# A change to a kernel

A Trainium2 kernel in raw Bass. Each change is traced through the code before it is run; then its result is given, and at the end why.

## The inputs

From the reference program:

~~~python
D_MODEL = 1024
BATCH = 1
SEQ = 256
DEPTH = 2
CHUNK = 64
EPS = 1e-6
ROPE_BASE = 10000.0
RET_HEADS = 4
RET_DIM = 128
RET_VDIM = 128
ATT_HEADS = 8
ATT_DIM = 64
ATT_LEFT_CHUNKS = 8
REL_CLIP = 128
REL_SIZE = CHUNK - 1 + REL_CLIP + 1
SB_HEADS = 16
SB_DIM = 64
SB_BLOCK = 128
N_EXPERTS = 16
N_GROUPS = 4
TOP_K = 2
D_EXPERT = 512
N_EVEN = (DEPTH + 1) // 2
N_ODD = DEPTH // 2
RET_W = RET_HEADS * RET_DIM
RET_VW = RET_HEADS * RET_VDIM
ATT_W = ATT_HEADS * ATT_DIM
EVEN_IN = 2 * RET_W + 2 * RET_VW + 3 * ATT_W
EVEN_MIX = RET_VW + ATT_W
EVEN_SPLITS = (RET_W, 2 * RET_W, 2 * RET_W + RET_VW, 2 * RET_W + 2 * RET_VW,
               2 * RET_W + 2 * RET_VW + ATT_W, 2 * RET_W + 2 * RET_VW + 2 * ATT_W)
SB_W = SB_HEADS * SB_DIM
ODD_IN = 3 * SB_W
HEAD_DIM = 64
ROPE_DIM = HEAD_DIM // 4
ROPE_THETA = 500000.0
Q_BLOCK = 128
FOX_HEADS = D_MODEL // (2 * HEAD_DIM)
NSA_HEADS = D_MODEL // (2 * HEAD_DIM)
NSA_KV_GROUPS = 2
NSA_HPG = NSA_HEADS // NSA_KV_GROUPS
def setup_inputs(seed=0):
    out = dict(first_inputs(seed))
    for name, value in second_inputs(seed + 1).items():
        if name != "x":
            out[name + "_2"] = value
    return out
def setup_inputs(seed=0):
    import zlib
    import numpy as np
    out = dict(_drawn_inputs(seed))
    spreads = {}
    factors = {'att_q_norm_g': 8.0,
     'att_k_norm_g': 3.837,
     'ev_cmp_pos_k_2': 29.431,
     'ev_cmp_pos_v_2': 4.089,
     'od_lambda_2': 8.0,
     'od_subln_g_2': 64.0,
     'att_rel_bias': 3.241}
    for name, (base, spread) in spreads.items():
        noise = np.random.default_rng([zlib.crc32(name.encode()), seed]).standard_normal(out[name].shape)
        drawn = base * np.exp(spread * noise) if base else spread * noise
        out[name] = __import__('jax').numpy.asarray(drawn.astype(out[name].dtype))
    for name, factor in factors.items():
        out[name] = (out[name] * factor).astype(out[name].dtype)
    return out
~~~

## The kernel

This version passes the check below. Parts that the changes do not touch are left out, as marked.

~~~python
import concourse.bass as bass
from concourse import mybir
from contextlib import ExitStack
import numpy as np
F32 = mybir.dt.float32
F32R = mybir.dt.float32r
I32 = mybir.dt.int32
ALU = mybir.AluOpType
ACT = mybir.ActivationFunctionType
AX = mybir.AxisListType
S, D = 256, 1024
TB = S // 128
KD = D // 128
CHUNK = 64
RET_HEADS, RET_DIM = 4, 128
ATT_HEADS = 8
HD = 64
EXPERTS, GROUPS, PER_GROUP, D_EXP = 16, 4, 4, 512
D_FF = 2816
EVEN_IN, ODD_IN, EV_IN, OD_IN = 3584, 3072, 2848, 3072
# ... lines 21 to 26 left out
NEG = -1.0e30
EPS = 1e-6
# ... lines 29 to 35 stand in the diff
        self.sem, self.at, self.n = sem, at, 0
    def up(self):
        self.n += 1
        return self.sem, 1
    def now(self):
        return self.sem, self.at + self.n
class Plan:
    def __init__(self):
        self.tiles, self.chunks, self.turns, self.splits = [], [], {}, []
# ... lines 45 to 49 left out
    def tile(self, user="pe", split=True):
# ... lines 51 to 54 left out
            t["order"] = self.pe_tiles
# ... lines 56 to 64 left out
    def tiles_of(self, count, **kind):
        return [self.tile(**kind) for _ in range(count)]
    def chunk(self, tile, last, evac):
        if last:
            ready = ("weights_used", self.tiles[tile]["order"] + 1)
        else:
            self.halves += 1
            ready = ("chunk_ready", self.halves)
        self.evac[evac] += 1
        self.chunks.append(dict(q=len(self.chunks), tile=tile, ready=ready, evac=evac, done=self.evac[evac]))
        return len(self.chunks) - 1
    def turn(self, name, items):
        self.turns[name] = (self.n_turns, items)
        self.n_turns += items
def make_plan():
    p = Plan()
    st = {"ada": []}
    def group(name, evac, width=512):
        ts = p.tiles_of(2)
        for t in ts:
            p.tiles[t]["size"] = 4 * width
        st.setdefault(name, []).append((ts, [p.chunk(ts[1], tb == 1, evac) for tb in range(TB)]))
    def proj(name, cols, evac):
        for j in range(-(-cols // 512)):
# ... lines 89 to 95 stand in the diff
        st[f"ffn{l}"] = p.tiles_of(3 * FFN_STEPS)[0]
        p.evac["dve"] += 4
# ... lines 98 to 102 left out
    for l in range(2):
        p.turn(f"mem{l}", KD)
        st[f"kv{l}"] = []
        for _ in range(2):
            ada(1)
            st[f"kv{l}"].append([p.chunk(None, False, "act") for i in range(2)])
    p.turn("a0h1", KD)
    for j in range(7):
# ... lines 111 to 118 stand in the diff
    experts(0)
    p.turn("a1h1", KD)
    for j in range(6):
        group("odd_in", "act")
# ... lines 123 to 142 left out
def build(nc, a, out):
    plan, st = make_plan()
    tiles, chunks, turns = plan.tiles, plan.chunks, plan.turns
    ctx = ExitStack()
    with ctx:
        def sb(name, shape, dt=F32):
            return ctx.enter_context(nc.sbuf_tensor(name, shape, dt))
        def sem(name):
            return ctx.enter_context(nc.semaphore(name))
# ... lines 152 to 155 left out
        X = sb("x_state", [128, TB, D])
        NB = sb("normed", [128, TB, D])
        PR = sb("projected", [128, TB * EVEN_IN])
        QK = sb("qk_features", [128, 16, S])
# ... lines 160 to 165 left out
        MOD = sb("modulation", [128, 2, 48])
        SCL = sb("gain_times_scale", [128, 4, KD])
        ABF = sb("ada_bias_features", [128, 2, 48])
        CF = sb("c_features", [128, KD])
        AG = sb("qk_norm_gains", [128, 3])
# ... lines 171 to 174 left out
        SCR = sb("scratch", [128, 8, 384])
        ST = sb("small", [128, 320])
        VAR = sb("variance", [128, 32])
        ROOT = sb("root", [128, 32])
        RSD = sb("reciprocal_root", [128, 32])
# ... lines 180 to 183 left out
        KEY = sb("slot_key", [128, TB])
        CMB = sb("combine", [128, TB, PER_GROUP])
        FINI = sb("finisher", [128, TB])
        RC = sb("sum_reciprocals", [128, 16])
        SHIFT = sb("row_shifts", [128, 8])
        SUMS = sb("row_sums", [128, 8])
# ... lines 190 to 194 left out
        FLAG = sb("overflow_flag", [128, 2], I32)
        ident, ones = CS[:, 0:128], CS[:, 256:384]
        before = CS[:, 128:256]
        strict = CS[:, 128:512]
        upto = CS[:, 512:640]
        after = CS[:, 640:768]
# ... lines 201 to 210 left out
        bias = AUX[:, :].rearrange("p (h n) -> p h n", h=ATT_HEADS)
        HT = QK[:, 0:8, :]
        MEM_HT = [HT, PR[:, 2048:4096].rearrange("p (k n) -> p k n", k=KD)]
        MEM_WEIGHTS = [x.rearrange("p (k n) -> p k n", k=KD)
                 for x in (AUX[:, 0:2048], SCR[:, :, :].rearrange("p a n -> p (a n)")[:, 0:2048], QK[:, 8:16, :].rearrange("p a b -> p (a b)"), PR[:, 5120:7168])]
        EARLY = QK[:, 8:11, :].rearrange("p a b -> p (a b)")[:, 0:640]
        chunk_mask = EARLY[:, 0:384]
        cos_a = EARLY[:, 384:512].rearrange("p (t n) -> p t n", t=TB)
        sin_a = EARLY[:, 512:640].rearrange("p (t n) -> p t n", t=TB)
        HH, HL = [PARTS[:, 2048 * i:2048 * (i + 1)].rearrange("p (k n) -> p k n", k=KD) for i in range(2)]
        ACC = [GB[:, 2, 512 * i:512 * (i + 1)] for i in range(2)]
        FIRST_ACC = [PR[:, 4096:4608], PR[:, 4608:5120]]
# ... lines 223 to 228 stand in the diff
        high_ready, split_ready = sem("weights_high_ready"), sem("weights_split")
        features_high, features_split = sem("features_high_ready"), sem("features_split")
        feature_turned, ffn_rows = sem("feature_transposed"), sem("ffn_rows_ready")
        weights_used = sem("weights_used")
        chunk_ready = sem("chunk_ready")
        by_name = {"weights_used": weights_used, "chunk_ready": chunk_ready}
        copied = {"act": sem("chunk_taken_by_act"), "dve": sem("chunk_taken_by_dve")}
        ada_summed = sem("ada_summed")
        mod_ready = sem("mod_in_psum")
        mod_taken = sem("mod_taken")
# ... lines 239 to 243 left out
        consts_loaded, more_loaded, late_loaded = sem("consts_loaded"), sem("more_loaded"), sem("late_loaded")
# ... lines 245 to 247 left out
        var_ready, root_ready, normed = sem("variance_ready"), sem("root_ready"), sem("normed")
# ... lines 249 to 252 left out
        values_ready, out_high, out_split = sem("weighted_values"), sem("attention_out_high"), sem("attention_out_split")
# ... lines 254 to 262 stand in the diff
        b0_roped, b1_roped, gates_summed = sem("b0_roped"), sem("b1_roped"), sem("gates_summed")
# ... lines 264 to 291 left out
        YE = PR[:, 0:4096]
        SEL = PR[:, 4096:4352].rearrange("p (t n) -> p t n", t=TB)
# ... lines 294 to 298 left out
        def slot(n):
            return W[:, n % RING, :]
# ... lines 301 to 307 left out
            return ap[:, i * size // 2:(i + 1) * size // 2]
# ... lines 309 to 315 stand in the diff
        STICKS = 8
        STICK_SETS = 3
        minus_upto, minus_ones = SCR[:, 0, 0:128], SCR[:, 0, 128:256]
# ... lines 319 to 415 left out
        CONSTS, MORE, LATE = 16 * 3, 16 * 8, 16 * 3
        block = ctx.enter_context(nc.Block())
        @block.sync
        def _(eng):
# ... lines 420 to 436 left out
            def group(ts, w, lo, width=512):
                for i, n in enumerate(ts):
                    load(n, cols(w, lo, width, 4 * i, 4), 4)
# ... lines 440 to 457 left out
                first_split = tiles[base]["split"]
# ... lines 459 to 472 left out
                    eng.wait_ge(split_ready, 2 * (tiles[base + PASSES * PASS_TILES + SPLITS - 1]["split"] + 1))
# ... lines 474 to 490 left out
                first_split = tiles[base]["split"]
# ... lines 492 to 502 left out
            for l in range(2):
                for i, w in enumerate(("ca_wk_2", "ca_wv_2")):
# ... lines 505 to 511 stand in the diff
            stream("even_out", a["even_w_out"][0], D)
# ... lines 513 to 546 left out
        def _(eng):
# ... lines 548 to 551 left out
            def loaded(n):
                for s in w_loaded[tiles[n]["slot"]]:
                    eng.wait_ge(s, tiles[n]["loaded"])
            def split(n):
                eng.wait_ge(split_ready, 2 * (tiles[n]["split"] + 1))
# ... lines 557 to 571 left out
            def turn(name, source, parts=128):
                first, items = turns[name]
                for i in range(items):
                    x = first + i
                    if x >= 4:
                        eng.wait_ge(turn_taken[x % 2], (x - 4) // 2 + 1)
                    for tb in range(TB):
                        mm = eng.transpose(B[x % 4][:, tb * 128:(tb + 1) * 128], source(i, tb), ident)
                    mm.then_inc(*trn.up())
            def turns_taken(name):
                first, items = turns[name]
                for e in range(2):
                    eng.wait_ge(turn_taken[e], (first + items) // 2)
# ... lines 585 to 606 left out
            def by_feature(source, first=0):
                def fresh(k):
# ... lines 609 to 612 left out
            def by_pair(k):
# ... lines 614 to 621 left out
                return by_feature(of_x, first)
# ... lines 623 to 630 stand in the diff
                    for tb, q in enumerate(qs):
                        if i == 0:
                            bank_free(q)
                        wait = None if fresh is None or tb else lambda k: fresh(4 * i + k)
                        mm = products(B[4 + q % 4][:, 0:n], [(tokens(4 * i + k, tb), (wh[:, k, :], wl[:, k, :]))
                                                             for k in range(4)], start=i == 0, stop=i == 1, fresh=wait)
                        if i == 1:
# ... lines 638 to 664 stand in the diff
                eng.wait_ge(normed, normed_n[0])
                turn(name, lambda i, tb: NB[:, tb, i * 128:(i + 1) * 128])
            def attention(pairs, between=lambda t: None):
                n, u0, o0 = len(pairs.items), pairs.first, pairs.first_out
                nb = len(pairs.out_banks)
                for t in range(n + 2):
# ... lines 671 to 682 left out
                    if t >= 2:
# ... lines 684 to 693 left out
                        for jb in range(TB):
                            to = slice(128, 256) if jb and not pairs.wide else slice(0, 256)
# ... lines 696 to 844 left out
                first_split = tiles[base]["split"]
# ... lines 846 to 868 left out
            def mem_keys(l):
                qs, w = st[f"kv{l}"][0], MEM_WEIGHTS[2 * l + 0]
# ... lines 871 to 873 left out
            def mem_values(l):
                qs, w = st[f"kv{l}"][1], MEM_WEIGHTS[2 * l + 1]
# ... lines 876 to 886 left out
            modulation((2, 3))
            mem_keys(1)
            modulation((2, 3))
            mem_values(1)
# ... lines 891 to 925 stand in the diff
            turn_normed("a0h2")
            turns_taken("a0h2")
# ... lines 928 to 930 left out
            eng.wait_ge(mod_taken, 20)
            P1 = pview(ODD_IN)
            eng.wait_ge(copied["act"], chunks[st["odd_in"][-1][1][-1]]["done"])
            turn("a1qk", lambda i, tb: P1[:, tb, i * 128:(i + 1) * 128])
            turns_taken("a1qk")
            def stick_scores(t, stop):
# ... lines 937 to 939 left out
                for to, keys, asks in ((slice(0, 256), slice(0, 128), slice(0, 256)),
                                       (slice(256, 384), slice(128, 256), slice(128, 256))):
                    for e in range(2):
                        rows = slice(HD * e, HD * (e + 1))
# ... lines 944 to 1058 left out
                s0, f0 = tiles[base]["split"], FFN_STEPS * l
# ... lines 1060 to 1112 left out
        def _(eng):
# ... lines 1114 to 1123 left out
            def splits(end):
                while at_split[0] < end:
                    s = at_split[0]
                    at_split[0] += 1
                    t = tiles[plan.splits[s]]
                    for i in range(2):
                        eng.wait_ge(w_loaded[t["slot"]][i], t["loaded"])
                        if s >= SPLITS and i == 0:
                            eng.wait_ge(weights_used, tiles[plan.splits[s - SPLITS]]["order"] + 1)
                        eng.activation(half_of(high(s), i, t["size"]), half_of(slot(t["n"]), i, t["size"]), ACT.Copy)\
                           .then_inc(high_ready, 1)
# ... lines 1135 to 1139 left out
            def take_turned(name, dst, affine=None, split=False):
                first, items = turns[name]
                for i in range(items):
                    x = first + i
                    if x % 2 == 0:
                        eng.wait_ge(turned, x + 1)
                        if affine is None or affine(i) is None:
                            ins = eng.activation(dst(i), B[x % 4][:, 0:S], ACT.Copy)
                        else:
                            g, s = affine(i)
                            if s is None:
                                ins = eng.activation(dst(i), B[x % 4][:, 0:S], ACT.Copy, scale=g)
                            else:
                                ins = eng.activation(dst(i), B[x % 4][:, 0:S], ACT.Identity, scale=g, bias=s)
                        ins.then_inc(turn_taken[0], 1)
                    if split and i % 2 == 1:
                        high_features(i - 1, 2, (x + 1) // 2)
# ... lines 1157 to 1169 left out
            def take_project(name, dst, end=len(plan.splits)):
                for j, (ts, qs) in enumerate(st[name]):
                    splits(min(end, tiles[ts[1]]["split"] + 3))
                    take_chunks(qs, lambda i: dst(j, i))
# ... lines 1174 to 1180 left out
            def take_root(src, width, count):
                eng.activation(ROOT[:, 0:width], src[:, 0:width], ACT.Sqrt, scale=1.0 / count, bias=EPS_[:, :])\
                   .then_inc(root_ready, 1)
            def root(width, count):
                roots[0] += 1
                eng.wait_ge(var_ready, roots[0])
                take_root(VAR, width, count)
# ... lines 1188 to 1231 left out
                    splits(tiles[ts[1]]["split"] + 3)
# ... lines 1233 to 1379 left out
            eng.wait_ge(squares, sq[0])
# ... lines 1381 to 1388 left out
            eng.wait_ge(squares, sq[0])
# ... lines 1390 to 1393 left out
            splits(tiles[st["even_in"][0][0][0]]["split"] + 2)
# ... lines 1395 to 1415 stand in the diff
            take_turned("a0h2", feature, lambda i: (SCL[:, 1, i:i + 1], MOD[:, 0, 24 + i:25 + i]))
# ... lines 1417 to 1425 left out
            for t in range(STICKS + 3):
                if t < STICKS:
                    eng.wait_ge(stick_scored, t + 1)
                    g = stick_logs_at(t)
                    eng.activation(g, stick_banks(t), ACT.Abs).then_inc(*done.up())
                    eng.wait_ge(*done.now())
                    eng.activation(g, g, ACT.Exp, scale=-1.0).then_inc(*done.up())
# ... lines 1433 to 1478 left out
                s = tiles[st[f"caq{l}"][0]]["split"]
# ... lines 1480 to 1488 left out
                splits(tiles[st[f"caq{l}"][0]]["split"] + 5)
# ... lines 1490 to 1527 left out
                end = tiles[st[f"ffn{l}"] + 3 * FFN_STEPS - 1]["order"] + 1
# ... lines 1529 to 1547 left out
        def _(eng):
# ... lines 1549 to 1551 left out
            def settle():
                eng.wait_ge(*vec.now())
            def await_act():
                told[0] += 1
                eng.wait_ge(told_act, told[0])
            def wide(ap, *shape):
                return ap.to_broadcast(list(shape))
# ... lines 1559 to 1562 left out
            def splits(end):
                while at_split[0] < end:
                    s = at_split[0]
                    at_split[0] += 1
                    n = plan.splits[s]
                    for i in range(2):
                        eng.wait_ge(high_ready, 2 * s + i + 1)
                        low_half(s, n, i, tiles[n]["size"])
# ... lines 1571 to 1574 left out
            def take_turned(name, dst, affine=None, split=False):
                first, items = turns[name]
                for i in range(items):
                    x = first + i
                    if split and i in (3, 5, 7):
                        low_features(i - 3, 2)
                    if x % 2 == 1:
                        eng.wait_ge(turned, x + 1)
                        if affine is None or affine(i) is None:
                            ins = eng.tensor_copy(dst(i), B[x % 4][:, 0:S])
                        else:
                            g, s = affine(i)
                            if s is None:
                                ins = eng.tensor_scalar(dst(i), B[x % 4][:, 0:S], g, None, ALU.mult)
                            else:
                                ins = eng.tensor_scalar(dst(i), B[x % 4][:, 0:S], g, s, ALU.mult, ALU.add)
                        ins.then_inc(turn_taken[1], 1)
                if split:
                    for k in range(max(0, items - 2), items, 2):
                        low_features(k, 2)
            def root(width):
                roots[0] += 1
                eng.wait_ge(root_ready, roots[0])
                eng.reciprocal(RSD[:, 0:width], ROOT[:, 0:width]).then_inc(*vec.up())
                settle()
# ... lines 1600 to 1607 left out
            def project(name, end=len(plan.splits), between=lambda j: None, before=()):
                for j, (ts, _) in enumerate(st[name]):
                    if j in before:
                        ada_steps(KD)
                    splits(min(end, tiles[ts[1]]["split"] + 3))
                    between(j)
            def add_projected(name, gate):
                for j, (ts, qs) in enumerate(st[name]):
                    splits(tiles[ts[1]]["split"] + 3)
# ... lines 1617 to 1678 left out
                splits(tiles[st[name][1][0][1]]["split"] + 3)
# ... lines 1680 to 1682 left out
            def rotate(v, cos, sin, half, tmp):
                x1, x2 = v[..., 0:half], v[..., half:2 * half]
                for dst, x, f in ((tmp[0], x1, cos), (tmp[1], x2, sin), (tmp[2], x1, sin), (tmp[3], x2, cos)):
                    V(dst, x, f, ALU.mult).then_inc(*vec.up())
                settle()
                V(x1, tmp[0], tmp[1], ALU.subtract).then_inc(*vec.up())
                V(x2, tmp[2], tmp[3], ALU.add).then_inc(*vec.up())
                settle()
# ... lines 1691 to 1732 left out
            def differences(ahead):
                n = ATT_HEADS
                for t in range(n + 2):
# ... lines 1736 to 1764 left out
                    if t in ahead:
                        splits(at_split[0] + 1)
# ... lines 1767 to 1807 stand in the diff
            def route(l):
                sc, sel = ST[:, 0:32], ST[:, 32:64]
                v4 = lambda ap: ap.rearrange("p (t g j) -> p t g j", t=TB, g=GROUPS)
                await_act()
                V(sel.rearrange("p (t e) -> p t e", t=TB), sc.rearrange("p (t e) -> p t e", t=TB),
                  wide(RB[:, :].unsqueeze(1), 128, TB, EXPERTS), ALU.add).then_inc(*vec.up())
# ... lines 1814 to 1822 left out
                for tb in range(TB):
                    V(E[tb], E[tb], wide(lower44.unsqueeze(1), 128, 4, 4, 4), ALU.mult).then_inc(*vec.up())
# ... lines 1825 to 2003 left out
            for j in (1, 2, 3):
                ada_take(j, (2, 3))
            splits(tiles[st["even_in"][0][0][0]]["split"] + 2)
# ... lines 2007 to 2072 stand in the diff
            experts(0)
            norm_x()
            take_turned("a1h1", feature, lambda i: (SCL[:, 2, i:i + 1], MOD[:, 1, i:i + 1]), True)
# ... lines 2076 to 2078 left out
            eng.tensor_scalar(minus_upto, before, 1.0, None, ALU.subtract).then_inc(*vec.up())
            eng.tensor_scalar(minus_ones, ones, -1.0, None, ALU.mult).then_inc(*vec.up())
            eng.tensor_copy(stick_ident, ident).then_inc(*vec.up())
            eng.tensor_scalar(stick_mask, strict, 1.0, 2.0 ** 100, ALU.subtract, ALU.mult).then_inc(*vec.up())
            settle()
            eng.memset(FINI[:, :], 0.0).then_inc(stick_consts, 1)
# ... lines 2085 to 2240 left out
                s = tiles[st[f"caq{l}"][0]]["split"]
# ... lines 2242 to 2248 left out
                splits(tiles[st[f"caq{l}"][0]]["split"] + 5)
# ... lines 2250 to 2311 left out
            V(nb, nb, wide(RSD[:, 0:16].unsqueeze(2), 128, 16, 128), ALU.mult).then_inc(b1_mixed, 1)
# ... lines 2313 to 2317 left out
        def _(eng):
            for dst, src in ((AG[:, :], a["qk_gains"]), (GB[:, 0:2, :], a["gate_bias"][0:2].partition_broadcast(128)),
# ... lines 2320 to 2322 left out
                eng.dma_start(dst, src).then_inc(more_loaded, 16)
# ... lines 2324 to 2329 stand in the diff
            for dst, src in ((possel[0:8], a["possel"]), (possel[64:72], a["possel"]),
# ... lines 2331 to 2390 left out
    rows = [g("norm1_g")[0], g("norm2_g")[0], g("norm1_g")[1], g("norm2_g")[1]]
# ... lines 2392 to 2402 left out
    at = np.clip(np.arange(S)[:, None] - np.arange(S)[None, :], -(CHUNK - 1), 128) + CHUNK - 1
# ... lines 2404 to 2420 left out
~~~

## The check

Each version is built for the chip and then run in the instruction-level simulator with its race detector on. The run must end, and the outputs must be finite and agree with the reference within bounds. A version can fail by a data race, a semaphore race, a deadlock, NaN or inf, wrong values, a read of memory that it has not written, or a refusal by the build. The simulator fills memory that was never written with NaN and refuses most reads of bytes that still belong to an earlier tile.

## Change 1, to the kernel above

~~~diff
--- before.py
+++ after.py
@@ -29,7 +29,10 @@
 FFN_STEP = 256
 FFN_STEPS = D_FF // FFN_STEP
 PASSES = GROUPS
-ADA_EVEN, ADA_A0, ADA_ODD, ADA_A1 = 6, 6, 4, 4
+ADA_EVEN, ADA_A0, ADA_ODD, ADA_A1 = 4, 8, 4, 4
+ADA_ON_PE = (9, 10, 12, 14)
+ADA_A0_ORDER = [8, 9, 10, 12, 11, 14, 13, 15]
+EVEN_ORDER = [0, 1, 4, 5, 2, 6, 3]
 PASS_TILES = 6 * PER_GROUP
 class Count:
     def __init__(self, sem, at=0):
@@ -89,7 +92,8 @@
             group(name, evac, min(512, cols - 512 * j))
     def ada(count):
         for _ in range(count):
-            st["ada"].append(p.tiles_of(2, user="ada"))
+            kind = dict(user="pe", split=False) if len(st["ada"]) in ADA_ON_PE else dict(user="ada")
+            st["ada"].append(p.tiles_of(2, **kind))
     def experts(l):
         st[f"moe{l}"] = p.tiles_of(PASSES * PASS_TILES)[0]
     def feed_forward(l):
@@ -111,8 +115,6 @@
         group("even_in", "act")
         if j < ADA_EVEN:
             ada(1)
-    p.turn("a0ret", 8)
-    p.turn("a0att", 8)
     ada(ADA_A0)
     proj("even_out", D, "dve")
     p.turn("a0h2", KD)
@@ -223,6 +225,10 @@
         SCRF = SCR[:, :, :].rearrange("p a n -> p (a n)")
         PS = ctx.enter_context(nc.psum_tensor("banks", [128, 8, 512], F32))
         B = [PS[:, i, :] for i in range(8)]
+        ADA_ON_DVE = [j for j in range(24) if j not in ADA_ON_PE]
+        def ada_sum(j):
+            n = ADA_ON_DVE.index(j)
+            return n, FIRST_ACC[j - 2] if j in (2, 3) else ACC[n % 2]
         def pview(n):
             return PR[:, 0:TB * n].rearrange("p (t n) -> p t n", t=TB)
         w_loaded = [[sem(f"weights_loaded{i}{h}") for h in "ab"] for i in range(RING)]
@@ -254,9 +260,12 @@
         diff_scores, diff_shifted, diff_probs = sem("diff_scores"), sem("diff_shifted"), sem("diff_probs")
         diff_joined, diff_turned, diff_copied = sem("diff_joined"), sem("diff_transposed"), sem("diff_copied")
         diff_values, diff_out, diff_squares = sem("diff_values"), sem("diff_out"), sem("diff_squares")
-        a0_rotated, a0_mixed = sem("a0_rotated"), sem("a0_mixed")
+        a0_turning, a0_rotated, a0_mixed = sem("a0_rotation_products"), sem("a0_rotated"), sem("a0_mixed")
+        bias_raised, bias_ready = sem("bias_raised"), sem("bias_ready")
+        a0_squared, a0_normed = sem("a0_heads_squared"), sem("a0_heads_normed")
+        a0_turned, a0_taken = sem("a0_pairs_transposed"), sem("a0_pairs_taken")
         ret_scores, ret_decayed = sem("retention_scores"), sem("retention_decayed")
-        ret_values, ret_out = sem("retention_values"), sem("retention_out")
+        ret_values, ret_squared = sem("retention_values"), sem("retention_squared")
         stick_consts, stick_scored, stick_log = sem("stick_consts"), sem("stick_scored"), sem("stick_log1p")
         stick_logs, stick_summed, stick_probs = sem("stick_logs"), sem("stick_summed"), sem("stick_probs")
         stick_valued, stick_high, stick_split = sem("stick_valued"), sem("stick_out_high"), sem("stick_out_split")
@@ -309,7 +318,7 @@
         def pair(n, k):
             s = tiles[n]["split"]
             return [ap.rearrange("p (k n) -> p k n", k=k) for ap in (high(s), low(s))]
-        AHEAD = {"b0": (0, 1, 12), "b1": (0, 1, 8)}
+        AHEAD = {"a0": (4, 5), "b0": (0, 1, 12), "b1": (0, 1, 8)}
         PASS_ORDER = [("g", 0), ("u", 0), ("g", 1), ("u", 1), ("d", 0), ("g", 2), ("u", 2), ("d", 1),
                       ("g", 3), ("u", 3), ("d", 2), ("d", 3)]
         PLACE = {x: i for i, x in enumerate(PASS_ORDER)}
@@ -505,7 +514,7 @@
                     ada()
                     eng.dma_start(MEM_WEIGHTS[2 * l + i], cols(a[w][l], 0, 256)).then_inc(kv_loaded[2 * l + i], 16)
             for j in range(7):
-                group(st["even_in"][j][0], a["even_w_in"][0], 512 * j)
+                group(st["even_in"][j][0], a["even_w_in"][0], 512 * EVEN_ORDER[j])
                 if j < ADA_EVEN:
                     ada()
             ada(ADA_A0)
@@ -623,8 +632,10 @@
             def chunk(q, steps, fresh=None):
                 bank_free(q)
                 finish_chunk(products(B[4 + q % 4][:, 0:steps[0][1][0].shape[-1]], steps, fresh=fresh), q)
-            def group(ts, qs, n, fresh):
+            def group(ts, qs, n, fresh, halfway=None):
                 for i, t in enumerate(ts):
+                    if i and halfway is not None:
+                        halfway()
                     split(t)
                     wh, wl = [ap.rearrange("p (k n) -> p k n", k=4) for ap in
                               (high(tiles[t]["split"])[:, 0:4 * n], low(tiles[t]["split"])[:, 0:4 * n])]
@@ -638,27 +649,43 @@
                             finish_chunk(mm, q)
                     if i == 0:
                         mm.then_inc(*used.up())
-            def project(name, width=None, between=lambda j: None, fresh=None):
+            def project(name, width=None, between=lambda j: None, fresh=None, halfway=None):
                 for j, (ts, qs) in enumerate(st[name]):
-                    group(ts, qs, 512 if width is None else min(512, width - 512 * j), None if j else fresh)
+                    group(ts, qs, 512 if width is None else min(512, width - 512 * j), None if j else fresh,
+                          halfway if j == len(st[name]) - 1 else None)
                     between(j)
             ada = [0]
             def modulation(banks):
                 j = ada[0]
                 ada[0] += 1
-                t = tiles[st["ada"][j][1]]
-                eng.wait_ge(ada_summed, 2 * (t["order"] + 1))
                 if j >= len(banks):
                     eng.wait_ge(mod_taken, j - len(banks) + 1)
-                bank = B[banks[j % len(banks)]]
+                modulate(j, banks[j % len(banks)])
+            def modulate(j, bank):
+                t, acc, bank = tiles[st["ada"][j][1]], ada_sum(j)[1], B[bank]
+                eng.wait_ge(ada_summed, 2 * (t["order"] + 1))
                 if (j % 12) // 2 in (2, 5):
-                    mm = eng.matmul(bank[:, :], ones, ACC[j % 2], start=True, stop=True)
+                    mm = eng.matmul(bank[:, :], ones, acc, start=True, stop=True)
                 else:
                     for i in range(4):
-                        acc = FIRST_ACC[j - 2] if j in (2, 3) else ACC[j % 2]
                         mm = eng.matmul(bank[:, i:i + 1], acc[:, i * 128:(i + 1) * 128], ones[:, 0:1],
                                         start=True, stop=True)
                 mm.then_inc(mod_ready, 1)
+            def modulate_a0(x):
+                j, bank = ADA_A0_ORDER[x], 6 + x % 2
+                if x >= 2:
+                    eng.wait_ge(mod_taken, 4 + ADA_EVEN + x - 1)
+                if j not in ADA_ON_PE:
+                    modulate(j, bank)
+                    return
+                for i, t in enumerate(st["ada"][j]):
+                    loaded(t)
+                    w = slot(t).rearrange("p (k n) -> p k n", k=4)
+                    for k in range(4):
+                        at = 4 * i + k
+                        mm = eng.matmul(B[bank][:, :], CF[:, at:at + 1].to_broadcast([128, 128]), w[:, k, :],
+                                        start=at == 0, stop=at == KD - 1)
+                    mm.then_inc(*used.up())
             normed_n = [0]
             def turn_normed(name):
                 normed_n[0] += 1
@@ -891,35 +918,62 @@
             modulation((2, 3))
             eng.wait_ge(mod_taken, 4)
             turn_normed("a0h1")
-            project("even_in", fresh=by_pair, between=lambda j: modulation((2, 3)) if j else None)
-            eng.wait_ge(mod_taken, 4 + ADA_EVEN)
-            eng.wait_ge(more_loaded, MORE)
             P0 = pview(EVEN_IN)
-            eng.wait_ge(a0_rotated, 1)
-            turn("a0ret", lambda i, tb: P0[:, tb, i * 128:(i + 1) * 128])
-            turn("a0att", lambda i, tb: P0[:, tb, 2048 + i * 128:2176 + i * 128])
-            turns_taken("a0att")
-            for h in range(RET_HEADS):
-                if h >= 2:
-                    eng.wait_ge(ret_decayed, h - 1)
-                b, kT, qT = B[h % 2], QK[:, 4 + h, :], QK[:, h, :]
+            def turn_a0(x, at):
+                if x >= 2:
+                    eng.wait_ge(a0_taken, x - 1)
+                for i in range(2):
+                    for tb in range(TB):
+                        mm = eng.transpose(B[x % 2][:, i * S + tb * 128:i * S + (tb + 1) * 128],
+                                           P0[:, tb, at + i * 128:at + (i + 1) * 128], ident)
+                mm.then_inc(a0_turned, 1)
+            def retention_scores(h):
+                b, kT, qT = B[(2, 3, 0, 1)[h]], QK[:, 4 + h, :], QK[:, h, :]
                 eng.matmul(b[:, 0:256], kT[:, 0:128], qT, start=True, stop=True)
                 eng.matmul(b[:, 256:384], kT[:, 128:256], qT[:, 128:256], start=True, stop=True)\
                     .then_inc(ret_scores, 1)
+            def retention_values(h):
+                eng.wait_ge(ret_decayed, (1, 2, 3, 4)[h])
+                if h == 2:
+                    eng.wait_ge(ret_decayed, 4)
+                at = 256 * (h % 2)
+                b, s_, v = B[2 + h // 2], SCR[:, h, :], (lambda jb: P0[:, jb, 1024 + 128 * h:1152 + 128 * h])
+                eng.matmul(b[:, at:at + 128], s_[:, 0:128], v(0), start=True, stop=True)
+                eng.matmul(b[:, at + 128:at + 256], s_[:, 128:256], v(0), start=True, stop=False)
+                eng.matmul(b[:, at + 128:at + 256], s_[:, 256:384], v(1), start=False, stop=True).then_inc(ret_values, 1)
+            def in_even(j):
+                if 1 <= j <= ADA_EVEN:
+                    modulation((2, 3))
+                if j == 4:
+                    eng.wait_ge(a0_rotated, 1)
+                    for x in range(4):
+                        turn_a0(x, 256 * x)
+                if j == 5:
+                    eng.wait_ge(a0_normed, 1)
+                    for x in range(4):
+                        turn_a0(4 + x, 2048 + 256 * x)
+                    eng.wait_ge(mod_taken, 4 + ADA_EVEN)
+                    eng.wait_ge(a0_taken, 4)
+                    for h in range(2):
+                        retention_scores(h)
+            def in_last_group():
+                eng.wait_ge(a0_taken, 8)
+                for h in range(2, RET_HEADS):
+                    retention_scores(h)
+            project("even_in", fresh=by_pair, between=in_even, halfway=in_last_group)
             for h in range(RET_HEADS):
-                eng.wait_ge(ret_decayed, h + 1)
-                if h >= 2:
-                    eng.wait_ge(ret_out, h - 1)
-                b, s_, v = B[2 + h % 2], SCR[:, h, :], (lambda jb: P0[:, jb, 1024 + 128 * h:1152 + 128 * h])
-                eng.matmul(b[:, 0:128], s_[:, 0:128], v(0), start=True, stop=True)
-                eng.matmul(b[:, 128:256], s_[:, 128:256], v(0), start=True, stop=False)
-                eng.matmul(b[:, 128:256], s_[:, 256:384], v(1), start=False, stop=True).then_inc(ret_values, 1)
-            eng.wait_ge(ret_out, 4)
+                retention_values(h)
+            eng.wait_ge(copied["act"], chunks[st["even_in"][5][1][1]]["done"])
+            modulate_a0(0)
+            modulate_a0(1)
             eng.wait_ge(a0_mixed, 1)
             for k in range(RET_HEADS):
                 turn_feature(of_normed, k)
             features_wait(RET_HEADS)
-            attention(Pairs("a0", P0), lambda t: modulation((6, 7)))
+            def in_a0(t):
+                modulate_a0(2 + t)
+            attention(Pairs("a0", P0), in_a0)
+            ada[0] += ADA_A0
             eng.wait_ge(mod_taken, 16)
             eng.wait_ge(out_split, PAIR_OUTS["a0"])
             project("even_out")
@@ -1395,21 +1449,41 @@
             eng.wait_ge(scales_ready, 1)
             take_turned("a0h1", feature, lambda i: (SCL[:, 0, i:i + 1], MOD[:, 0, i:i + 1]), True)
             P0 = pview(EVEN_IN)
-            take_project("even_in", lambda j, tb: P0[:, tb, j * 512:(j + 1) * 512],
-                         tiles[st["even_in"][-1][0][1]]["split"] + 1)
-            root(32, HD)
-            eng.wait_ge(more_loaded, MORE)
-            take_turned("a0ret", lambda i: QK[:, i, :])
-            take_turned("a0att", lambda i: QK[:, 8 + i, :], lambda i: (AG[:, i // 4:i // 4 + 1], None))
+            end = tiles[st["even_in"][-1][0][1]]["split"] + 1
+            def take_a0(x, gain=1.0):
+                eng.wait_ge(a0_turned, x + 1)
+                eng.activation(QK[:, 2 * x:2 * x + 2, :].rearrange("p k n -> p (k n)"), B[x % 2][:, :], ACT.Copy, scale=gain)\
+                    .then_inc(a0_taken, 1)
+            for j, (ts, qs) in enumerate(st["even_in"]):
+                at = 512 * EVEN_ORDER[j]
+                splits(min(end, tiles[ts[1]]["split"] + 3))
+                if j == 4:
+                    root(32, HD)
+                for tb, q in enumerate(qs):
+                    eng.wait_ge(by_name[chunks[q]["ready"][0]], chunks[q]["ready"][1])
+                    if j in (2, 3):
+                        room = (1536, 3072)[j - 2]
+                        eng.activation(P0[:, tb, room:room + 512], B[4 + q % 4][:, :], ACT.Square).then_inc(a0_squared, 1)
+                    eng.activation(P0[:, tb, at:at + 512], B[4 + q % 4][:, :], ACT.Silu if j == 6 else ACT.Copy)\
+                        .then_inc(copied["act"], 1)
+                if j == 4:
+                    for x in range(4):
+                        take_a0(x)
+                if j == 5:
+                    eng.wait_ge(more_loaded, MORE)
+                    eng.wait_ge(bias_ready, 1)
+                    for x in range(4):
+                        take_a0(4 + x, AG[:, x // 2:x // 2 + 1])
             for h in range(RET_HEADS):
                 eng.wait_ge(ret_values, h + 1)
-                eng.activation(NB[:, :, h * 128:(h + 1) * 128], B[2 + h % 2][:, 0:256].rearrange("p (t n) -> p t n", t=TB),
-                               ACT.Copy).then_inc(ret_out, 1)
-            eng.activation(P0[:, :, 1536:2048], P0[:, :, 1536:2048], ACT.Silu).then_inc(*told.up())
-            root(8, RET_DIM)
+                for tb in range(TB):
+                    at = 256 * (h % 2) + 128 * tb
+                    eng.activation(P0[:, tb, 128 * h:128 * (h + 1)], B[2 + h // 2][:, at:at + 128], ACT.Square,
+                                   accum_out=VAR[:, 4 * tb + h:4 * tb + h + 1]).then_inc(ret_squared, 1)
+            eng.wait_ge(ret_squared, TB * RET_HEADS)
+            take_root(VAR, 8, RET_DIM)
             take_features(RET_HEADS)
-            attention(Pairs("a0", P0))
-            splits(at_split[0] + 1)
+            attention(Pairs("a0", P0), AHEAD["a0"])
             take_project("even_out", None)
             norm_x(1)
             eng.wait_ge(scales_ready, 2)
@@ -1767,41 +1841,54 @@
             ada_at = [0]
             def ada_steps(count):
                 for _ in range(count):
-                    j, k = divmod(ada_at[0], KD)
-                    if j == len(st["ada"]):
+                    n, k = divmod(ada_at[0], KD)
+                    if n == len(ADA_ON_DVE):
                         return
                     ada_at[0] += 1
-                    acc, t = FIRST_ACC[j - 2] if j in (2, 3) else ACC[j % 2], tiles[st["ada"][j][k // 4]]
+                    j = ADA_ON_DVE[n]
+                    acc, t = ada_sum(j)[1], tiles[st["ada"][j][k // 4]]
                     w = slot(t["n"]).rearrange("p (k n) -> p k n", k=4)[:, k % 4]
                     if k % 2 == 0:
                         eng.wait_ge(w_loaded[t["slot"]][k % 4 // 2], t["loaded"])
                     if k == 0:
-                        if j >= 4:
-                            eng.wait_ge(mod_ready, j - 1)
+                        if n >= 4:
+                            eng.wait_ge(mod_ready, n - 1)
                         ins = eng.tensor_scalar(acc, w, CF[:, 0:1], None, ALU.mult)
                     else:
                         if k % 2 == 0:
-                            eng.wait_ge(ada_summed, 4 * j + k // 2)
+                            eng.wait_ge(ada_summed, 4 * n + k // 2)
                         else:
                             settle()
                         ins = eng.scalar_tensor_tensor(out=acc, in0=w, scalar=CF[:, k:k + 1], in1=acc, op0=ALU.mult,
                                                        op1=ALU.add)
                     ins.then_inc(*(vec.up() if k % 2 == 0 else (ada_summed, 1)))
-            def ada_take(j, banks):
+            ada_taken = [0]
+            def ada_take(j, banks, room=None):
                 l, i = j // 12, j % 12
                 if j == 16:
                     eng.wait_ge(gates_loaded, 16)
-                eng.wait_ge(mod_ready, j + 1)
-                bank = B[banks[j % len(banks)]]
+                if j in ADA_ON_PE:
+                    eng.wait_ge(weights_used, tiles[st["ada"][j][1]]["order"] + 1)
+                else:
+                    eng.wait_ge(mod_ready, ada_sum(j)[0] + 1)
+                bank, to = B[banks[j % len(banks)]], MOD[:, l, 4 * i:4 * i + 4]
+                ada_taken[0] += 1
                 if i // 2 in (2, 5):
                     g = GB[:, int(i // 2 == 5), (i % 2) * 512:(i % 2 + 1) * 512]
                     V(g, bank[:, :], g, ALU.add).then_inc(mod_taken, 1)
                 else:
-                    V(MOD[:, l, 4 * i:4 * i + 4], bank[:, 0:4], ABF[:, l, 4 * i:4 * i + 4], ALU.add)\
-                        .then_inc(mod_taken, 1)
+                    new = bank[:, 0:4]
+                    if j in ADA_ON_PE:
+                        rows = lambda ap: ap.rearrange("p (i f) -> p i f", i=4)
+                        V(rows(room), rows(bank), wide(ident.unsqueeze(1), 128, 4, 128), ALU.mult).then_inc(*vec.up())
+                        settle()
+                        eng.tensor_reduce(to, rows(room), AX.X, ALU.add).then_inc(*vec.up())
+                        settle()
+                        new = to
+                    V(to, new, ABF[:, l, 4 * i:4 * i + 4], ALU.add).then_inc(mod_taken, 1)
                 if i in (3, 9):
                     n = 2 * l + i // 6
-                    eng.wait_ge(mod_taken, j + 1)
+                    eng.wait_ge(mod_taken, ada_taken[0])
                     at = 8 + 24 * (i // 6)
                     eng.scalar_tensor_tensor(out=SCL[:, n, :], in0=MOD[:, l, at:at + 8], scalar=1.0, in1=GM[:, n, :],
                                              op0=ALU.add, op1=ALU.mult).then_inc(scales_ready, 1)
@@ -2007,66 +2094,50 @@
             eng.wait_ge(scales_ready, 1)
             take_turned("a0h1", feature, lambda i: (SCL[:, 0, i:i + 1], MOD[:, 0, i:i + 1]), True)
             eng.wait_ge(more_loaded, MORE)
+            P0 = pview(EVEN_IN)
             def in_even(j):
-                if j:
+                if 1 <= j <= ADA_EVEN:
                     ada_take(3 + j, (2, 3))
-                if j == 1:
-                    eng.wait_ge(late_loaded, LATE)
-                    V(bias, bias, bias, ALU.add).then_inc(*vec.up())
-                if j == 2:
-                    settle()
-                    V(bias, bias, bias, ALU.add).then_inc(*vec.up())
                 if j == 3:
-                    settle()
-                    eng.scalar_tensor_tensor(out=bias, in0=bias, scalar=2.0, in1=wide(chunk_mask.unsqueeze(1), 128, 8, 384),
-                                             op0=ALU.mult, op1=ALU.add).then_inc(*vec.up())
+                    eng.wait_ge(a0_squared, 4)
+                    for x, at in enumerate((1536, 3072)):
+                        for tb in range(TB):
+                            to = 16 * tb + 8 * x
+                            ins = eng.tensor_reduce(VAR[:, to:to + 8], P0[:, tb, at:at + 512].rearrange("p (h n) -> p h n", h=8),
+                                                    AX.X, ALU.add)
+                    ins.then_inc(var_ready, 1)
+                if j == 4:
+                    root(32)
+                    eng.wait_ge(copied["act"], chunks[st["even_in"][3][1][1]]["done"])
+                    for tb in range(TB):
+                        q = P0[:, tb, 2048:3072].rearrange("p (h n) -> p h n", h=16)
+                        ins = V(q, q, wide(RSD[:, 16 * tb:16 * tb + 16].unsqueeze(2), 128, 16, HD), ALU.mult)
+                    ins.then_inc(a0_normed, 1)
             project("even_in", tiles[st["even_in"][-1][0][1]]["split"] + 1, in_even, range(ADA_EVEN))
-            P0 = pview(EVEN_IN)
-            eng.wait_ge(copied["act"], chunks[st["even_in"][-1][1][-1]]["done"])
-            tmp = [NB[:, i // 2, (i % 2) * 512:(i % 2 + 1) * 512].rearrange("p (h n) -> p h n", h=8) for i in range(4)]
-            for tb in range(TB):
-                rotate(P0[:, tb, 0:1024].rearrange("p (h n) -> p h n", h=8), wide(cos_a[:, tb].unsqueeze(1), 128, 8, 64),
-                       wide(sin_a[:, tb].unsqueeze(1), 128, 8, 64), 64, tmp)
-            for tb in range(TB):
-                q = P0[:, tb, 2048:3072]
-                V(NB[:, tb, :], q, q, ALU.mult).then_inc(*vec.up())
-            settle()
-            for tb in range(TB):
-                ins = eng.tensor_reduce(VAR[:, 16 * tb:16 * tb + 16], NB[:, tb, :].rearrange("p (h n) -> p h n", h=16),
-                                        AX.X, ALU.add)
-            ins.then_inc(var_ready, 1)
-            root(32)
-            for tb in range(TB):
-                q = P0[:, tb, 2048:3072].rearrange("p (h n) -> p h n", h=16)
-                ins = V(q, q, wide(RSD[:, 16 * tb:16 * tb + 16].unsqueeze(2), 128, 16, HD), ALU.mult)
-            ins.then_inc(a0_rotated, 1)
-            take_turned("a0ret", lambda i: QK[:, i, :])
-            take_turned("a0att", lambda i: QK[:, 8 + i, :], lambda i: (AG[:, i // 4:i // 4 + 1], None))
+            eng.wait_ge(late_loaded, LATE)
             for h in range(RET_HEADS):
                 eng.wait_ge(ret_scores, h + 1)
-                V(SCR[:, h, :], B[h % 2][:, 0:384], SCR[:, h, :], ALU.mult).then_inc(ret_decayed, 1)
-            eng.wait_ge(ret_out, 4)
-            sq = NB[:, :, 512:1024]
-            ret = NB[:, :, 0:512]
-            V(sq, ret, ret, ALU.mult).then_inc(*vec.up())
-            settle()
-            eng.tensor_reduce(VAR[:, 0:8].rearrange("p (t a) -> p t a", t=TB), sq.rearrange("p t (a n) -> p t a n", n=128),
-                              AX.X, ALU.add).then_inc(var_ready, 1)
+                V(SCR[:, h, :], B[(2, 3, 0, 1)[h]][:, 0:384], SCR[:, h, :], ALU.mult).then_inc(ret_decayed, 1)
+            ada_steps(KD)
             root(8)
-            for tb in range(TB):
-                r = NB[:, tb, 0:512].rearrange("p (h n) -> p h n", h=4)
-                V(r, r, wide(RSD[:, 4 * tb:4 * tb + 4].unsqueeze(2), 128, 4, 128), ALU.mult).then_inc(*vec.up())
-            settle()
-            await_act()
-            V(ret, ret, P0[:, :, 1536:2048], ALU.mult).then_inc(a0_mixed, 1)
-            ada_steps(KD)
+            eng.wait_ge(copied["act"], chunks[st["even_in"][-1][1][-1]]["done"])
+            for h in range(RET_HEADS):
+                for tb in range(TB):
+                    at = 256 * (h % 2) + 128 * tb
+                    ins = eng.scalar_tensor_tensor(out=NB[:, tb, 128 * h:128 * (h + 1)], in0=B[2 + h // 2][:, at:at + 128],
+                                                   scalar=RSD[:, 4 * tb + h:4 * tb + h + 1],
+                                                   in1=P0[:, tb, 1536 + 128 * h:1664 + 128 * h], op0=ALU.mult, op1=ALU.mult)
+            ins.then_inc(a0_mixed, 1)
+            room = P0[:, 0, 512:1024]
+            ada_take(8, (6,))
             low_parts(RET_HEADS)
+            ada_take(9, (7,), room)
+            eng.wait_ge(bias_ready, 1)
             def in_a0(t):
-                ada_steps(min(KD, 16 * KD - ada_at[0]))
-                if t < ADA_A0:
-                    ada_take(10 + t, (6, 7))
-            attention(Pairs("a0", P0), (), in_a0)
-            splits(at_split[0] + 1)
+                ada_steps(min(5, 24 - (ada_at[0] - 9 * KD)))
+                if t >= 1:
+                    ada_take(ADA_A0_ORDER[1 + t], (6 + (1 + t) % 2,), room)
+            attention(Pairs("a0", P0), AHEAD["a0"], in_a0)
             add_projected("even_out", 0)
             norm_x()
             take_turned("a0h2", feature, lambda i: (SCL[:, 1, i:i + 1], MOD[:, 0, 24 + i:25 + i]))
@@ -2324,6 +2395,30 @@
             eng.wait_ge(copied["act"], chunks[st["kv1"][1][-1]]["done"])
             for dst, src in ((bias, a["rel_bias"]), (EARLY, a["early"]), (SCR[:, 0:RET_HEADS, :], a["decay"])):
                 eng.dma_start(dst, src).then_inc(late_loaded, 16)
+            P0 = pview(EVEN_IN)
+            eng.wait_ge(late_loaded, LATE)
+            eng.wait_ge(copied["act"], chunks[st["even_in"][1][1][1]]["done"])
+            turning = Count(a0_turning)
+            for tb in range(TB):
+                v = P0[:, tb, 0:1024].rearrange("p (h n) -> p h n", h=8)
+                x1, x2 = v[..., 0:64], v[..., 64:128]
+                cos, sin = [x[:, tb].unsqueeze(1).to_broadcast([128, 8, 64]) for x in (cos_a, sin_a)]
+                tmp = [NB[:, i // 2, (i % 2) * 512:(i % 2 + 1) * 512].rearrange("p (h n) -> p h n", h=8) for i in range(4)]
+                if tb:
+                    eng.wait_ge(*turning.now())
+                for dst, x, f in ((tmp[0], x1, cos), (tmp[1], x2, sin), (tmp[2], x1, sin), (tmp[3], x2, cos)):
+                    eng.tensor_tensor(dst, x, f, ALU.mult).then_inc(*turning.up())
+                eng.wait_ge(*turning.now())
+                eng.tensor_tensor(x1, tmp[0], tmp[1], ALU.subtract).then_inc(*turning.up())
+                eng.tensor_tensor(x2, tmp[2], tmp[3], ALU.add).then_inc(*turning.up())
+            eng.wait_ge(*turning.now())
+            eng.memset(FINI[:, :], 0.0).then_inc(a0_rotated, 1)
+            for h in range(ATT_HEADS):
+                eng.tensor_scalar(bias[:, h], bias[:, h], HD ** 0.5, None, ALU.mult).then_inc(bias_raised, 1)
+            for h in range(ATT_HEADS):
+                eng.wait_ge(bias_raised, h + 1)
+                ins = eng.tensor_tensor(bias[:, h], bias[:, h], chunk_mask, ALU.add)
+            ins.then_inc(bias_ready, 1)
             eng.wait_ge(x_ready, 4)
             eng.dma_start(GB[:, 0:2, :], a["gate_bias"][2:4].partition_broadcast(128)).then_inc(gates_loaded, 16)
             eng.wait_ge(x_ready, 8)
~~~

### Trace

1. The hunks in order.
 - Constants: ADA_EVEN 4, ADA_A0 8, `ADA_ON_PE`, two order lists.
 - Plan: four ada pairs become unsplit PE tiles; turns a0ret/a0att go.
 - `ada_sum`: accumulator by DVE index.
 - Semaphores: a0_*, bias_*, ret_squared added; ret_out removed.
 - AHEAD gains "a0": (4, 5).
 - Sync: even_in columns loaded by EVEN_ORDER.
 - PE: `halfway`, `modulate`, `modulate_a0` (banks 6/7), `turn_a0` (banks 0/1), scores in banks 2,3,0,1, values in banks 2,2,3,3.
 - ACT: early Squares, Silu at evacuation, `take_a0` into QK, head sums into VAR.
 - DVE: new `ada_take` with `room`, norm at j=3/4, decay, mix into NB.
 - Pool: rotation through NB, bias scaling and mask.

2. Ada counts. Pairs 0-3 fall in the kv loop, 4-7 in even_in, 8-15 in ADA_A0, then 4+4, for 24. ADA_ON_DVE is 0-8, 11, 13, 15, 16-23, so index(8)=8, 11→9, 13→10, 15→11. PE raises mod_ready in the order 8, 11, 13, 15, which matches `ada_sum(j)[0] + 1`. PE tiles are consumed as 9, 10, 12, 14, their plan order, one `used.up()` per tile, so `order + 1` stays right.

3. Does the handshake in attention stop? PE calls `modulate_a0(2 + t)`; the old six modulations imply t = 0..5, giving x = 2..7. It waits mod_taken ≥ 9+t. DVE takes 8 and 9 beforehand (9, then 10), and at t=1 takes x=2. PE t=2 needs 11, met by DVE t=1; PE t=5 needs 14, met at DVE t=4. The last take, x=7 (j=15), needs a DVE trip t=6. That loop is left out; the old guard `if t < ADA_A0` fits a seventh trip. DVE sums 5 steps per trip: 5, 10, 15, 20, 24. j=11 is complete at t=1, j=13 at t=3, j=15 at t=4; each precedes the PE use without a cycle. No stall appears in the printed lines.

4. PE-made modulation values. The stationary operand is CF broadcast to [128,128], so every row of the bank holds the 512 sums. Gate j=10 adds the whole bank. For 9, 12, 14, multiplying by ident and reducing leaves column 128i+p on partition p, with a settle before each dependent read. `room` is P0[:, 0, 512:1024], rotated keys already transposed into QK; DVE has passed ret_scores, which follows that. Scale j=9 needs 8 and 9, taken in order; j=15 follows 14.

5. Rotation on Pool. It waits late_loaded and the copy of group 1, token block 1. Four products raise a0_turning, a wait follows, then subtract and add, and the second block waits for all of them. NB was read by the a0h1 transposes, which precede the projection. PE waits a0_rotated before turn_a0(0). The Trainium skill warns that consecutive Pool instructions are not a barrier between cores; the dependent steps here have full waits and stay in their own partitions.

6. Bias and EARLY. chunk_mask and cos/sin sit in QK 8..10, which take_a0(4) overwrites. ACT waits `bias_ready, 1` first, and Pool's last add raises it. 8·bias + mask equals the old triple doubling.

7. Norm of attention q,k. ACT Squares at j=2,3 use columns 1536 and 3072, not yet projected (they come at j=6 and j=5). Could ACT overwrite them before DVE reduces? ACT's `root(32, HD)` at j=4 waits var_ready, after the reduces. DVE scales 2048:3072 after root and raises a0_normed; PE waits for it at j=5.

8. Transposes and scores. turn_a0 fills 512 fp32 columns, one bank; x≥2 waits a0_taken ≥ x-1. Scores 0,1 use banks 2,3 after mod_taken 8 and a0_taken 4. Scores 2,3 use banks 0,1 after a0_taken 8. The open projection group lives in banks 4/5 (q=20,21), so its written-bits are untouched. Banks 6/7 held q=18,19, and PE waits for that copy before modulate_a0(0).

9. Values. `b, s_, v = B[2 + h // 2]`, `at = 256 * (h % 2)`. Trips: h=0 → bank 2 columns 0:256; h=1 → bank 2 columns 256:512; h=2,3 the same in bank 3. Waits: ret_decayed 1, 2, then 3 and 4, then 4. Against DVE's reads of the scores these suffice: bank 2 is released at 1, bank 3 at 2.

10. Who else touches those banks? ACT:
 `eng.wait_ge(ret_values, h + 1)` and then `eng.activation(P0[...], B[2 + h // 2][:, at:at + 128], ACT.Square, ...)`.
 For h=0 ACT goes at ret_values ≥ 1 and reads bank 2 columns 0:128 and 128:256. PE, having raised ret_values to 1, only needs ret_decayed ≥ 2 to write bank 2 columns 256:512 for h=1. Question: does any line hold PE off until ACT's read ends, or ACT until h=1 is written? PE waits only on ret_decayed, raised by DVE. ret_squared is waited only by ACT itself. The old `if h >= 2: eng.wait_ge(ret_out, h - 1)` is removed, and formerly each head alternated banks 2 and 3. Copies of group 6 come earlier on ACT and order its reads only after the projection. So nothing orders the pair.

11. Are disjoint columns harmless? The Trainium skill's PSUM page says a TensorE write and a ScalarE read in one bank and 32-partition quadrant collide even at disjoint columns, and that guarding must go by bank and quadrant. Both accesses cover all 128 partitions. The same pair recurs in bank 3: ACT h=2 at ret_values 3, PE h=3 with no further wait. How often they overlap depends on ACT's last Silu evacuations, which can delay the h=0 read, so the overlap is possible rather than certain in time; in ordering terms it is open.

12. The final DVE mix reads banks 2 and 3 after root_ready, behind all eight Squares, so it is clear of ACT and PE. `take_root` skips var_ready on ACT and DVE raises none there, so counts agree. told/await_act lose one each.

13. Splits ahead at t=4,5 occur on both ACT and DVE, replacing the one after attention; the end of even_in is unchanged. Their buffers and ring size are left out.

14. Weighing: dependencies, counts and reuse close elsewhere in the printed lines. The one open item is the two-heads-per-bank sharing between PE's values for h=1 and h=3 and ACT's Squares for h=0 and h=2. The forecast is a PSUM bank conflict reported as a data race; a detector that compares only bytes would let this version through.

Verdict before the run: it fails with a data race (chance of passing: 40 in 100).

### Result

The version failed with a data race.

~~~text
PsumBankConflict: PSUM bank conflict (core 0): Activation READ(banks) and the earlier PE WRITE(banks) both use PSUM bank 2, partitions 0-31, and nothing orders them: the earlier instruction is PE instruction #520 and engine Activation is only synchronized with PE instructions through #517.
Prior Instruction I-2115 :  PE Matmult out=[dt.float32@banks_set+1408:[[4096, 128], [1, 128]]] in=[dt.float32@projected_set+4736:[[7168, 128], [1, 128]], dt.float32@scratch_set+640:[[3072, 128], [1, 128]]] start_tensor_calc=False stop_tensor_calc=True tile_size=(128, 128) tile_position=(0, 0)  update:S[retention_values]++1
Current Instruction I-7911 : ACT Activation wait:S[retention_values]>=1 out=[dt.float32@projected_set:[[7168, 128], [1, 128]], dt.float32@variance_set:[[32, 128], [1, 1]]] in=[dt.float32@banks_set+1024:[[4096, 128], [1, 128]], 0, 1, 0] func=ActivationFunctionType.Square  update:S[retention_squared]++1
~~~

## Trying a fix

Steps 10 and 11 found this fault: ACT I-7911, let go by `retention_values` >= 1, reads bank 2 at 1024 while PE #520 (I-2115, h=1) writes 1408. ACT has to wait for both heads of its bank, 2 then 4, which also mends bank 3.

~~~diff
--- before.py
+++ after.py
@@ -1476,5 +1476,5 @@
                         take_a0(4 + x, AG[:, x // 2:x // 2 + 1])
             for h in range(RET_HEADS):
-                eng.wait_ge(ret_values, h + 1)
+                eng.wait_ge(ret_values, 2 * (h // 2) + 2)
                 for tb in range(TB):
                     at = 256 * (h % 2) + 128 * tb
~~~

ACT now reads bank 2 only after heads 0 and 1 are written, and bank 3 only after heads 2 and 3; PE's next head pair uses the other bank. The larger counts rest on `ret_decayed`, which DVE raises without these Squares, so no cycle arises. The remaining risk is a later fault that the conflict hid, likely in the new modulation order or the left-out attention loop. Chance of passing: 72 in 100.

The patched version passed the check.

The run confirms that waiting for 2 and then 4 removes the conflict, and the check found no deadlock or later fault behind it; the patched version was not run on a chip. The patch cures the fault. It gives up ACT squaring head 0 or 2 while PE multiplies head 1 or 3. The order could also be placed on PE, as waits on `ret_squared` for 2 before head 1 and 6 before head 3.

## Why change 1 failed

The rule is that two engines may not use one PSUM bank in one 32-partition quadrant without ordering, even at disjoint columns. It comes from the Trainium skill's PSUM page. Before the change the old code alternated banks 2 and 3 by head, and PE's wait on `ret_out` held it off a bank until ACT had copied it out. A chip would be exposed too: the page measured `PSUM_COLLISION` and mostly wrong reads.

The trace in hindsight. The forecast was right. Step 10 decided it, by asking what holds PE off bank 2 once ACT passes `ret_values` at 1; step 11 supplied the bank-by-quadrant rule.

One detail is false. Step 6 says "QK 8..10, which take_a0(4) overwrites"; that call writes `QK[:, 8:10, :]`, slots 8 and 9, and take_a0(5) writes slot 10. Both follow the same `bias_ready` wait, so the closure holds.

Steps 3 and 13 lean on left-out lines. The result settles step 14's doubt: between two engines in PSUM the checker works by bank and partition quadrant, not by bytes. The second place named, heads 2 and 3 in bank 3, is closed in the patched version by the wait for 4.

To carry over. When a change packs two heads' matmul outputs into the same PSUM bank and 32-partition quadrants, and another engine reads them, check that the reader of the first head waits for the second head's matmul or that PE waits for the reader; separate columns do not order them.
